# A change to a kernel

A Trainium2 kernel in raw Bass. Each change is traced through the code before it is run; then its result is given, and at the end why.

## The inputs

From the reference program:

~~~python
D_MODEL = 1024
BATCH = 1
SEQ = 512
DEPTH = 1
N_HEADS = 8
HEAD_DIM = 64
ATT_WIDTH = N_HEADS * HEAD_DIM
PATTERNS = ((128, 1), (512, 4), (2048, 16))
SSM_GROUPS = 16
SSM_GROUP_CH = 16
SSM_WIDTH = SSM_GROUPS * SSM_GROUP_CH
SSM_STATE = 64
D_FF = 2048
CONV_W = 3
IN_WIDTH = 3 * ATT_WIDTH + SSM_WIDTH + 2 * D_MODEL
EPS = 1e-6
NEG_INF = -1e30
DEPTH_2 = 2
MIX_WIDTH = D_MODEL
ATTN_HEADS = 8
ATTN_HEAD_DIM = 64
ATTN_DIM = ATTN_HEADS * ATTN_HEAD_DIM
CONV_DIM = D_MODEL // 4
CONV_WIDTH = 3
POOL_WINDOWS = (2, 4, 8, 16)
N_POOL_GROUPS = len(POOL_WINDOWS)
POOL_DIM = D_MODEL // 4
POOL_GD = POOL_DIM // N_POOL_GROUPS
D_FF_2 = 2816
Q_BLOCK = 128
RMS_EPS = 1e-6
SPLIT_SIZES = (ATTN_DIM, ATTN_DIM, ATTN_DIM, CONV_DIM, CONV_DIM, CONV_DIM, POOL_DIM)
IN_PROJ_WIDTH = sum(SPLIT_SIZES)
SPLIT_POINTS = tuple(int(v) for v in np.cumsum(SPLIT_SIZES)[:-1])
_drawn_inputs = setup_inputs
def setup_inputs(seed=0):
    out = dict(first_inputs(seed))
    for name, value in second_inputs(seed + 1).items():
        if name != "x":
            out[name + "_2"] = value
    return out
def setup_inputs(seed=0):
    import zlib
    import numpy as np
    out = dict(_drawn_inputs(seed))
    spreads = {}
    factors = {'g_mix': 8.0,
     'b_gate': 8.0,
     'a_re': 64.0,
     'a_im': 60.408,
     'log_dt': 64.0,
     'b_re': 64.0,
     'b_im': 64.0,
     'c_re': 64.0,
     'c_im': 64.0,
     'b_glu': 8.0,
     'g_ffn': 6.137,
     'b_conv': 8.0}
    for name, (base, spread) in spreads.items():
        noise = np.random.default_rng([zlib.crc32(name.encode()), seed]).standard_normal(out[name].shape)
        drawn = base * np.exp(spread * noise) if base else spread * noise
        out[name] = __import__('jax').numpy.asarray(drawn.astype(out[name].dtype))
    for name, factor in factors.items():
        out[name] = (out[name] * factor).astype(out[name].dtype)
    return out
~~~

## The kernel

This version passes the check below. Parts that the changes do not touch are left out, as marked.

~~~python
from collections import namedtuple
from contextlib import ExitStack
import concourse.bass as bass
from concourse import mybir
F32 = mybir.dt.float32
F32R = mybir.dt.float32r
ALU = mybir.AluOpType
ACT = mybir.ActivationFunctionType
P = 128
T = 512
D = 1024
DC = D // P
# ... lines 13 to 15 left out
TB = T // P
# ... lines 17 to 23 left out
HALF2 = 11
# ... lines 25 to 31 left out
MIX2_IN = 10
# ... lines 33 to 57 left out
NORMS = 3 * LAYERS + 1
# ... lines 59 to 64 left out
        self.eng, self.sem, self.at, self.calls = eng, sem, 0, 0
# ... lines 66 to 74 left out
def program(nc, d):
    ctx = ExitStack()
    with ctx:
        def sb(name, shape, dt=F32):
            return ctx.enter_context(nc.sbuf_tensor(name, shape, dt))
        def sem(name):
            return ctx.enter_context(nc.semaphore(name))
# ... lines 82 to 88 left out
        h_hi = sb("h_hi", [P, HALF2, T], F32R)
        h_lo = sb("h_lo", [P, HALF2 + 1, T], F32R)
# ... lines 91 to 118 left out
        f_sq, gf_sq, f_acc, cross, cross_acc, gf_acc = (slot(n) for n in range(6))
        root_f, inv_f, inv_u, scaled, gf_total, cross_total, grown = (
            slot(11)[:, 128 + 4 * n:132 + 4 * n] for n in range(7))
        totals = slot(11)[:, 144:144 + 2 * TB]
        x_sum = stat[:, 0:TB]
        root_x, inv_x = stat[:, 0:TB], stat[:, TB:2 * TB]
# ... lines 125 to 168 left out
        ada_row = [slot(20)[:, 0:2 * P], slot(20)[:, 2 * P:4 * P], slot(22)]
        gate_sum, shift_sum, gate2_sum = slot(20, 2), slot(18, 4), slot(24, 2)
        x_sq = slots(0, 8)
# ... lines 172 to 179 stand in the diff
        halves = (slice(0, T // 2), slice(T // 2, T))
        half_bank, half_rows = (unit_bank[1], unit_bank[0]), (stat_bank, mix[0])
        sum_bank = (mix[1], *score, unit_bank[0])
        root_last = out_bank[:, TB:2 * TB]
        carry = stat_bank
        x_ux = mix
        group_bank = (*unit_bank, score[1])
# ... lines 187 to 193 stand in the diff
        ada_loaded = [sem(f"ada_loaded{i}") for i in range(DC)]
        second_loaded = [sem(f"second_loaded{i}") for i in range(DC)]
        third_loaded = sem("third_loaded")
# ... lines 197 to 207 left out
        u_full, u_last, totals_ready = sem("u_full"), sem("u_last"), sem("totals_ready")
        x1_sums, x1_root, x1_inverse, x1_spread = (
            sem(n) for n in ("x1_sums", "x1_root", "x1_inverse", "x1_spread"))
        sums_ready, cross_ready, cross_sums, grown_ready, root_ready, inverse_ready, spread_ready, rstd_ready = (
            sem(n) for n in ("sums_ready", "cross_ready", "cross_sums", "grown_ready", "root_ready",
# ... lines 213 to 216 left out
        taken = [sem(f"taken{i}") for i in range(2)]
# ... lines 218 to 226 left out
        fsq_ready = sem("fsq_ready")
# ... lines 228 to 231 left out
        x_ready = sem("x_ready")
# ... lines 233 to 261 left out
            sem(n) for n in ("pool_in", "pool_done", "phi_ready", "conv2_ready", "chi_ready", "cat_ready"))
        vec_step, act_step = sem("vec_step"), sem("act_step")
        pool_step, turn_ready = sem("pool_step"), sem("turn_ready")
        vec_passed = sem("vec_passed")
# ... lines 266 to 271 stand in the diff
            at, n = TABS[name]
            return tabs[:, at + a:at + (n if b is None else b)]
        def as32(ap):
            return ap.bitcast(F32)
# ... lines 276 to 292 left out
        def _(sp_eng):
# ... lines 294 to 423 left out
            for c in (*POOL_SUMS, DC - 1):
                if c in POOL_SUMS:
                    e.wait_ge(x_summed, DC + POOL_SUMS.index(c) + 1)
                else:
                    e.wait_ge(x_ready, DC * (NORMS - 1) + 1)
# ... lines 429 to 431 left out
        def _(e):
# ... lines 433 to 483 left out
            e.sem_inc(turn_ready, 1)
# ... lines 485 to 492 left out
            def grow_x(r):
                e.wait_ge(totals_ready, r + 1)
# ... lines 495 to 497 left out
                if r == 0:
                    e.tensor_tensor(x_sum, scaled, inv_f, ALU.mult).then_inc(grown_ready, 1)
# ... lines 500 to 504 left out
                e.tensor_tensor(x_sum, x_sum, grown, ALU.add).then_inc(grown_ready, 1)
# ... lines 506 to 541 left out
        def _(e):
# ... lines 543 to 586 left out
            def keep_warm(n, bank=score[0]):
                for _ in range(n):
                    e.matmul(bank[:, 0:P], tab("ident"), tab("ident"), start=True, stop=True)
            def token_sums(sums, src, first=True, last=True, blocks=range(TB)):
                for b in blocks:
                    mm = e.matmul(sums[:, b:b + 1], src[:, b * P:(b + 1) * P], tab("ones", 0, 1),
                                  start=first and b == 0, stop=last and b == TB - 1)
                return mm
# ... lines 595 to 605 left out
            def third_high(p, c):
# ... lines 607 to 609 left out
                for w in (w_hi, w_lo):
                    e.matmul(unit_bank[0][:], w[:, 0, c * P:(c + 1) * P], u_hi[:, c, :],
                             start=c == 0 and w is w_hi, stop=False)
            def third_rest(p, early):
                for c in range(early):
                    e.matmul(unit_bank[0][:], w_hi[:, 0, c * P:(c + 1) * P], u_lo[:, c, :], start=False, stop=False)
# ... lines 616 to 639 left out
            def last_unit(r, p, n_k):
# ... lines 641 to 655 left out
                def sums(hf, src, first):
                    for b in (2 * hf, 2 * hf + 1):
                        mm = e.matmul(square_sum[:, b:b + 1], src[:, b * P:(b + 1) * P], tab("ones", 0, 1),
# ... lines 659 to 663 left out
                def sums_of_last(hf):
                    e.wait_ge(half_squared, hf + 1)
                    sums(hf, gf_sq, False).then_inc(half_summed, 1)
# ... lines 667 to 687 left out
                    e.matmul(sum_bank[n][:, halves[1]], tab("ident"), f[:, c, halves[1]], start=False,
                             stop=True).then_inc(x_joined, 1)
            def first_norm():
                def sums():
                    e.wait_ge(cross_ready, 1)
                    token_sums(square_sum, f_acc).then_inc(sums_ready, 1)
                    token_sums(gf_sum, gf_acc).then_inc(cross_sums, 1)
                first_units(FIRST_OF_NORM, {3: sums, 4: lambda: spread(1, inv_f, stat_bank),
                                            6: lambda: spread(2, inv_u, mix[1])})
# ... lines 697 to 713 stand in the diff
            def h_chunk(h0):
                return lambda c: e.wait_ge(h_ready, h0 + c + 1)
            def down(p0, h0, n_k, pairs=DC // 2, joined=None):
# ... lines 717 to 720 left out
                if joined is not None:
                    p = p0 + looped
                    unit(p, 0, from_h, from_h_lo, range(n_k))
                    unit(p, 1, from_h, from_h_lo, range(n_k), bank=joined_bank, begin=joined == 0, end=joined == 1)
            def turn_v(free, free_at, src_sem, src_at, done):
                e.wait_ge(free, free_at)
                e.wait_ge(src_sem, src_at)
                for i in range(TB):
                    mm = e.transpose(out_bank[:, i * P:(i + 1) * P], vT_st[:, i * P:(i + 1) * P], tab("ident"))
                mm.then_inc(done, 1)
            def mixer2(l):
                pm = mix2(l)
                def values(j):
                    J = HEAD_PAIRS * l + j
                    e.wait_ge(v2_ready, J + 1)
                    e.wait_ge(a_ready, 8 * J + 2 * TB)
                    for i in range(TB):
                        for h in range(2):
                            rows = slice(HD * h, HD * h + HD)
                            mm = e.matmul(out_bank[rows, i * P:T], v_nat[:, i, rows],
                                          a_turned[h][:, i * T:(i + 1) * T - i * P], start=i == 0, stop=i == TB - 1)
                    mm.then_inc(pv2_done, 1)
                def head_pair(j):
                    J = HEAD_PAIRS * l + j
                    def z(h):
                        if h == 0:
                            for s in range(2):
                                e.wait_ge(taken[s], pm + 2 * j + 2)
                            e.wait_ge(qk_turned, 64 * (J + 1))
                        for n, b in enumerate(WIDEST_FIRST):
# ... lines 751 to 754 left out
                            if 2 * J + h:
                                e.wait_ge(a_ready, TB * (2 * J + h - 1) + n + 1)
                            e.matmul(z_bank[b][:, 0:(b + 1) * P], q[rows, b * P:(b + 1) * P], k[rows, 0:(b + 1) * P],
                                     start=True, stop=True).then_inc(z_done, 1)
                    def turn_logs(h):
                        for n, b in enumerate(WIDEST_FIRST):
                            e.wait_ge(log_a_ready, 8 * J + TB * h + n + 1)
# ... lines 762 to 765 left out
                    unit(pm + 2 * j + 1, 1, from_u, from_u_lo, range(DC // 2), signal="first", end=False)
# ... lines 767 to 769 left out
                    unit(pm + 2 * j + 1, 1, from_u, from_u_lo, range(DC // 2, DC), first=DC // 2, signal="last", begin=False)
                    in_unit(pm + 2 * j + 2, 0)
                    turn_logs(0)
                    turn_v(o2_taken, J + 1, taken[0], pm + 2 * j + 3, v2_turned)
                    z(1)
                    in_unit(pm + 2 * j + 2, 1)
                    in_unit(pm + 2 * j + 3, 0)
# ... lines 777 to 780 left out
                in_unit(pm + 2 * HEAD_PAIRS + 1, 1)
# ... lines 782 to 790 left out
                with e.Fori(0, DC // 2) as i:
                    unit(pm + MIX2_IN + i, 0, from_h, from_h_lo, EIGHT,
                         before=cat_chunk)
                    unit(pm + MIX2_IN + i, 1, from_h, from_h_lo, EIGHT)
                norm(3 * l + 2, ffn2(l, 1) + 1)
            def ada_part(half, k):
                e.wait_ge((second_loaded if half else ada_loaded)[k], 16)
                for q in range(4):
                    mm = e.matmul(out_bank[32 * q:32 * q + 32, 0:2 * P], c_act[:, k:k + 1].broadcast_to([P, 32]),
# ... lines 800 to 823 left out
            for k in EIGHT:
                ada_part(0, k)
                if k == 3:
                    e.wait_ge(x_added, 1)
                    token_sums(score[1][:, 0:TB], x_sq[:, 0, :]).then_inc(x0_sums, 1)
# ... lines 829 to 1021 left out
            for l in range(LAYERS):
                for s_ffn in range(2):
                    k_norm = 2 * s_ffn
                    for half in range(2):
# ... lines 1026 to 1030 left out
                        with e.Fori(2 - 2 * half, HALF2) as i:
# ... lines 1032 to 1035 left out
                        down(p0 + HALF2, 16 + 44 * l + 22 * s_ffn + HALF2 * half, HALF2, DC // 2 - last,
                             half if r < NORMS - 1 else None)
                    if last:
                        p = p0 + HALF2 + DC // 2 - 1
                        unit(p, 0, from_h, from_h_lo, range(HALF2))
                        last_unit(r, p, HALF2)
                    else:
                        norm(r, (ffn2(l + 1, 0) if s_ffn else mix2(l)) + 1)
# ... lines 1044 to 1046 left out
        def _(e):
# ... lines 1048 to 1050 left out
            def refill(p, s, n=D):
# ... lines 1052 to 1055 left out
                e.activation(w_hi[:, s, 0:n], raw[:, s, 0:n], ACT.Copy).then_inc(hi_ready, 1)
            def square(q, c):
                if c >= 2:
                    e.wait_ge(sq_used, DC * q + c - 1)
                e.activation(sq[:, c % 2, :], x[:, c, :], ACT.Square).then_inc(sq_ready, 1)
            def token_root(out, src):
                e.activation(out, src, ACT.Sqrt, bias=eps[:], scale=1.0 / D).then_inc(root_ready, 1)
            def f_squares(p, s, part, c, g):
                e.wait_ge(taken[s], p + 2)
                settled()
                fc = part[:, bass.ds(c, 1), :].rearrange("p a t -> p (a t)")
                e.activation(f_sq, fc, ACT.Square).then_inc(fsq_ready, 1)
                if g is not None:
                    e.activation(gf_sq, fc, ACT.Square, scale=g(c)).then_inc(fsq_ready, 1)
            def first_high(q, s):
                e.wait_ge(first_loaded[s], 16 * (q + 1))
                e.activation(first_hi[:, s, :], first_raw[:, s, :], ACT.Copy).then_inc(first_hi_ready, 1)
            def norm(r, p, part, g):
                ahead = r < NORMS - 1
                g = g if ahead else None
                def pair(i):
                    for s in range(2):
                        refill(p + i + 1, s, D if r in (2, 5) or r == 0 else RING)
                        f_squares(p + i, s, part, 2 * i + s, g)
# ... lines 1080 to 1088 left out
                f_squares(p, 0, part, DC - 2, g)
                if not ahead:
                    for hf, cs in enumerate(halves):
                        e.wait_ge(half_taken, hf + 1)
                        e.activation(gf_sq[:, cs], part[:, DC - 1, cs], ACT.Square).then_inc(half_squared, 1)
                        at = slice(2 * hf, 2 * hf + 2)
                        e.wait_ge(half_summed, hf + 1)
                        e.activation(root_last[:, at], square_sum[:, at], ACT.Sqrt, bias=eps[:],
                                     scale=1.0 / D).then_inc(half_root, 1)
# ... lines 1098 to 1101 left out
                    for n, c in enumerate(PE_SUMS):
                        e.wait_ge(x_joined, n + 1)
                        e.activation(x[:, c, halves[1]], sum_bank[n][:, halves[1]], ACT.Copy).then_inc(x_copied, 1)
                        if n:
                            store(n - 1)
                    store(len(PE_SUMS) - 1)
                    return
# ... lines 1109 to 1118 stand in the diff
                    e.activation(u_hi[:, c, :], x[:, c, :], ACT.Identity, scale=gain).then_inc(uhi_ready, 1)
# ... lines 1120 to 1126 stand in the diff
                        e.wait_ge(grown_ready, r + 1)
                        token_root(root_u, x_sum)
                refill(p + 1, 1)
                e.wait_ge(spread_ready, 2 * r + 2)
                e.activation(rstd[:], out_bank[:], ACT.Copy).then_inc(rstd_ready, 1)
            def first_norm(p):
                def high(p, s, c):
# ... lines 1134 to 1137 left out
                    e.activation(uc, xc, ACT.Identity, scale=final_gain[:, bass.ds(c, 1)]).then_inc(uhi_ready, 1)
                def squares(p, s, c):
                    high(p, s, c)
                    xc = x[:, bass.ds(c, 1), :].rearrange("p a t -> p (a t)")
                    e.activation(f_sq, xc, ACT.Square).then_inc(fsq_ready, 1)
                    e.activation(gf_sq, xc, ACT.Square, scale=col("g_final", c)).then_inc(fsq_ready, 1)
# ... lines 1144 to 1153 left out
                refill(p + 1, 0)
                squares(p, 0, DC - 2)
                squares(p, 1, DC - 1)
                e.wait_ge(sums_ready, 1)
                token_root(root_f, square_sum)
                e.wait_ge(cross_sums, 1)
                e.activation(totals[:, 0:TB], gf_sum, ACT.Copy).then_inc(totals_ready, 1)
                e.wait_ge(grown_ready, 1)
                token_root(root_u, x_sum)
                refill(p + 1, 1)
                e.wait_ge(spread_ready, 2)
                e.activation(rstd[:], mix[1][:], ACT.Copy).then_inc(rstd_ready, 1)
            def post_gain(r):
                table, at = (cols, COLS["norm_g"][0]) if r % 3 == 2 else (half_g, 0)
                return lambda c: table[:, bass.ds(at + (2 * r - 1) * DC + c, 1)]
# ... lines 1169 to 1181 left out
            for c in range(DC):
                e.activation(x_sq[:, c, :], x[:, c, :], ACT.Square).then_inc(x_squared, 1)
            def take_row(used, m, row):
                e.wait_ge(ada_used, used)
                e.activation(ada_row[m], row, ACT.Copy).then_inc(row_ready, 1)
            e.wait_ge(x0_sums, 1)
            e.activation(root_x, score[1][:, 0:TB], ACT.Sqrt, bias=eps[:], scale=1.0 / D).then_inc(x0_root, 1)
            take_row(DC, 0, out_bank[:, 0:2 * P])
# ... lines 1190 to 1194 left out
            e.activation(third_hi[:], third_raw[:], ACT.Copy).then_inc(hi_ready, 1)
            for c in range(2, 4):
                shifted(0, c)
            take_row(2 * DC, 1, out_bank[:, 0:2 * P])
# ... lines 1199 to 1201 left out
            for s in range(2):
                e.wait_ge(unit_done, s + 1)
                e.activation(us[:, s, :].rearrange("p (s k) -> p s k", s=STRIDE),
                             unit_bank[s].rearrange("p (k s) -> p s k", s=STRIDE), ACT.Copy).then_inc(taken[s], 1)
            def stage_q(bank):
                e.activation(q_st, bank[:], ACT.Copy, scale=-ATT_SCALE).then_inc(taken[0], 1)
            refill(in_pair(0, 1), 0)
            stage_q(group_bank[2])
            for n, bank in enumerate((score[0], *mix, out_bank)):
                e.wait_ge(B_turned, n + 1)
                e.activation(slot(12 + n), bank[:], ACT.Copy).then_inc(B_ready, 1)
            def gate(s, g):
                settled()
                e.activation(gates[:, bass.ds(g, 1), :].rearrange("p a t -> p (a t)"), unit_bank[s][:],
                             ACT.Identity, bias=col("b_gate", g)).then_inc(taken[s], 1)
            def take_out(j):
                e.wait_ge(pv_done, j + 1)
                e.activation(h_hi[:, 7 + j, :], out_bank[:], ACT.Copy).then_inc(ohi_ready, 1)
            def heads(j):
                def exps(n):
# ... lines 1222 to 1224 left out
                    e.activation(nsc[:, h, 0:W], nsc[:, h, 0:W], ACT.Exp, bias=stat[:, n:n + 1],
                                 scale=-1.0).then_inc(p_ready, 1)
                def divide(n):
# ... lines 1228 to 1230 left out
                    e.activation(nsc[:, h, 0:W], nsc[:, h, 0:W], ACT.Identity,
                                 scale=stat[:, 16 + n:17 + n]).then_inc(p_scaled, 1)
                last = j == HEAD_PAIRS - 1
                refill(in_pair(j, 1), 1)
                e.activation(k_st, unit_bank[1][:], ACT.Copy).then_inc(taken[1], 1)
                refill(in_pair(j, 2), 0)
                e.activation(vT_st, unit_bank[0][:], ACT.Copy).then_inc(taken[0], 1)
                if j:
                    take_out(j - 1)
                else:
                    for n, bank in enumerate((*score, *mix)):
                        e.wait_ge(bu_done, n + 1)
                        e.activation(f[:, n, :], bank[:], ACT.Copy).then_inc(bu_ready, 1)
                for n, (p, s) in enumerate(((2, 1), (3, 0), (3, 1), (4, 0))):
# ... lines 1245 to 1247 left out
                    else:
                        e.wait_ge(s_done, 8 * j + 8)
                        stage_q(unit_bank[0])
                    if j == 1 and n in (1, 2):
                        e.wait_ge(k_done, n)
                        e.activation(K_small[0:32, 4 * n - 4:4 * n, :].rearrange("p i n -> p (i n)"),
                                     stat_bank[0:32, :], ACT.Copy).then_inc(k_taken, 1)
                    if last and n in (1, 2):
                        e.wait_ge(y_done, n)
                        e.activation(y_chunk[:, 4 * n - 4:4 * n, :].rearrange("p i k -> p (i k)"), stat_bank[:],
                                     ACT.Copy).then_inc(y_taken, 1)
# ... lines 1259 to 1275 left out
            for m in range(2):
                e.wait_ge(yy_ready, m + 1)
                e.activation(h_hi[:, 5 + m, :].rearrange("p (k s) -> p k s", s=STRIDE),
                             ssm_y[:, m, :].rearrange("p (s k) -> p k s", s=STRIDE), ACT.Copy).then_inc(yhi_ready, 1)
# ... lines 1280 to 1282 left out
            def merge(i, n):
# ... lines 1284 to 1287 left out
                for s in range(2):
# ... lines 1289 to 1291 left out
                    e.activation(u_hi[:, bass.ds(2 * i + s, 1), :].rearrange("p a t -> p (a t)"),
                                 out_bank[:], ACT.Copy).then_inc(mhi_ready, 1)
# ... lines 1294 to 1296 left out
            def squares_along(q, p0, refills):
# ... lines 1298 to 1307 left out
                for hf, cs in enumerate(halves):
# ... lines 1309 to 1312 left out
                    e.activation(sq[:, (DC - 1) % 2, cs], x[:, DC - 1, cs], ACT.Square).then_inc(x_half_squared, 1)
# ... lines 1314 to 1317 left out
            e.activation(root_f, square_sum, ACT.Sqrt, bias=eps[:], scale=1.0 / D).then_inc(x1_root, 1)
# ... lines 1319 to 1327 left out
            for half in range(2):
                p0 = FFN1 + half * FFN1_HALF
                def hidden1(i, first=False):
# ... lines 1331 to 1338 left out
                    e.activation(a_pad[:, 2:T + 2], banks[0][:], ACT.Copy).then_inc(first_taken if first else taken[0], 1)
# ... lines 1340 to 1347 left out
                    e.activation(h_hi[:, bass.ds(i, 1), :].rearrange("p a t -> p (a t)"), ffn_h,
                                 ACT.Copy).then_inc(hhi_ready, 1)
# ... lines 1350 to 1359 left out
            for l in range(LAYERS):
                for s_ffn in range(2):
                    e.preload_act_table_set("silu_and_others")
                    r = 3 * l + 2 * s_ffn + 1
                    for half in range(2):
                        p0 = ffn2(l, s_ffn, half)
                        h0 = 16 + 44 * l + 22 * s_ffn + HALF2 * half
                        def hidden(i, n, ahead=True):
# ... lines 1368 to 1377 left out
                            e.activation(h_hi[:, bass.ds(i, 1), :].rearrange("p a t -> p (a t)"), ffn_h,
                                         ACT.Copy).then_inc(hhi_ready, 1)
# ... lines 1380 to 1395 left out
                    pm = mix2(l)
                    e.preload_act_table_set("natural_log_exp_and_others")
                    refill(pm + 2, 0)
                    def take_out(j):
                        e.wait_ge(pv2_done, HEAD_PAIRS * l + j + 1)
                        settled()
                        e.activation(h_hi[:, j, :], out_bank[:], ACT.Copy).then_inc(ohi2_ready, 1)
                    for j in range(HEAD_PAIRS):
                        J = HEAD_PAIRS * l + j
                        def size(h, n):
                            b = WIDEST_FIRST[n]
                            W = (b + 1) * P
                            e.wait_ge(z_done, 8 * J + TB * h + n + 1)
                            e.activation(softp[:, b, 0:W], z_bank[b][:, 0:W], ACT.Abs).then_inc(act_step, 1)
                        def shrunk(h, n, step):
# ... lines 1411 to 1413 left out
                            e.activation(az, az, ACT.Exp, scale=-1.0).then_inc(act_step, 1)
# ... lines 1415 to 1432 left out
                        def weights(h):
                            if h == 0 and J:
                                e.wait_ge(pv2_done, J)
                            for n, b in enumerate(WIDEST_FIRST):
                                e.wait_ge(log_a_turned, 8 * J + TB * h + n + 1)
# ... lines 1438 to 1450 left out
                    for m in range(2):
                        e.wait_ge(conv2_ready, 2 * l + m + 1)
                        e.activation(h_hi[:, 4 + m, :], cx[:, 2 + m, :], ACT.Copy).then_inc(chi_ready, 1)
                    take_out(HEAD_PAIRS - 1)
                    for m in range(2):
                        e.wait_ge(pool_done, 2 * l + m + 1)
                        settled()
                        e.activation(h_hi[:, 6 + m, :], score[m][:], ACT.Identity,
                                     scale=col("pool_scale", 2 * l + m)).then_inc(phi_ready, 1)
# ... lines 1460 to 1463 left out
        def _(e):
# ... lines 1465 to 1468 left out
            def passed():
                e.sem_inc(vec_passed, 1)
            def flat(ap):
                return ap.rearrange("p a t -> p (a t)")
            for free in (*taken, o_taken, o2_taken):
                e.sem_inc(free, 1)
# ... lines 1475 to 1481 left out
            e.sem_inc(prep_ready, 1)
# ... lines 1483 to 1534 left out
            e.reciprocal(inv_x, root_x).then_inc(x0_inverse, 1)
# ... lines 1536 to 1591 left out
            def take_half(half):
# ... lines 1593 to 1600 left out
                e.sem_inc(mod_ready, 1)
# ... lines 1602 to 1620 left out
            e.sem_inc(B_padded, 1)
# ... lines 1622 to 1678 left out
            def split_out(j):
                e.wait_ge(ohi_ready, j + 1)
                e.tensor_tensor(h_lo[:, j, :], out_bank[:], as32(h_hi[:, 7 + j, :]), ALU.subtract).then_inc(o_taken, 1)
# ... lines 1682 to 1684 left out
            def heads(j):
# ... lines 1686 to 1692 left out
                def weigh(n):
# ... lines 1694 to 1698 left out
                    e.reciprocal(stat[:, 16 + n:17 + n], stat[:, 8 + n:9 + n]).then_inc(p_weighted, 1)
                def take_probs(n):
# ... lines 1701 to 1704 left out
                    e.tensor_copy(pT(h, b).rearrange("p i t -> p (i t)"), mix[h][:, 0:(b + 1) * P]).then_inc(
# ... lines 1706 to 1712 left out
                e.tensor_copy(v_nat.rearrange("p i d -> p (i d)"), out_bank[:]).then_inc(v_ready, 1)
                weigh(0)
                weigh(1)
                for n in range(0, 2 * TB, 2):
# ... lines 1717 to 1728 left out
                    if n >= 4 and j == 0:
                        grow(C_grown, STRIDE + 1, per_state("c_re"), per_state("c_im"), True, (n // 2 - 2,), (4, 6))
                        if n == 6:
                            e.sem_inc(C_ready, 1)
# ... lines 1733 to 1764 left out
            for i in range(DC // 2):
                for s in range(2):
# ... lines 1767 to 1772 left out
                    e.tensor_tensor(slot(25), unit_bank[s][:], g_att, ALU.mult).then_inc(taken[s], 1)
                    e.wait_ge(taken[s], p + 2)
                    e.tensor_tensor(out_bank[:], stat_bank[:], slot(25), ALU.add).then_inc(merged_ready, 1)
# ... lines 1776 to 1792 left out
            for k in range(DC):
                add_ada(k, 64, 2 * DC, ada_shift[k % 3], (*score, *mix), shift_sum)
                if k:
# ... lines 1796 to 1798 left out
                    e.sem_inc(sq_used, 1)
# ... lines 1800 to 1807 left out
            e.reciprocal(inv_f, root_f).then_inc(x1_inverse, 1)
            take_turned(4, 24, score[1])
            amplify(1, "g_ffn", 32)
            e.sem_inc(mod_ready, 1)
# ... lines 1812 to 1822 left out
            e.sem_inc(prep_ready, 1)
            for half in range(2):
                p0 = FFN1 + half * FFN1_HALF
                def hidden1(i, first=False):
# ... lines 1827 to 1842 left out
                    else:
                        e.wait_ge(unit_done, 2 * (p0 + i) + 2)
                        e.tensor_tensor(ffn_h, unit_bank[1][:], ffn_s, ALU.mult).then_inc(taken[1], 1)
# ... lines 1846 to 1850 left out
                if half == 0:
                    for i in range(1, HALF1):
                        for k in range(2 * i - 2, 2 * i if i <= DC // 2 else 2 * i - 2):
                            add_ada(k, 80, 6 * DC, ada_gate[:, k % 4, :], mix, gate2_sum)
                        hidden1(i)
                    take_reduced(4, out_bank, 40, DC)
# ... lines 1857 to 1862 left out
            def last_halves(g):
# ... lines 1864 to 1868 left out
                def inverse(hf):
                    at = slice(2 * hf, 2 * hf + 2)
                    e.wait_ge(half_root, hf + 1)
                    e.reciprocal(inv_f[:, at], root_last[:, at]).then_inc(half_inverse, 1)
                def scale(hf, c, out, done):
# ... lines 1874 to 1879 left out
                for c in range(DC):
# ... lines 1881 to 1884 left out
                    scale(0, c, f[:, c, halves[0]], f_scaled)
                e.wait_ge(half_spread, 2)
                for c in range(DC - 1):
                    scale(1, c, f[:, c, halves[1]], f_scaled if c in POOL_SUMS else t_ready)
                c, cs = DC - 1, halves[1]
                step(e.scalar_tensor_tensor(unit_bank[1][:, cs], f[:, c, cs], g(c), half_rows[1][:, cs], ALU.mult,
                                            ALU.mult))
                e.tensor_tensor(x[:, c, cs], unit_bank[1][:, cs], x[:, c, cs], ALU.add).then_inc(x_ready, 1)
            def norm(r, p, take, part, g, update):
                ahead, crossed = r < NORMS - 1, 0 < r < NORMS - 1
# ... lines 1895 to 1898 left out
                if crossed:
# ... lines 1900 to 1903 left out
                def add_gf(c, out):
                    e.wait_ge(fsq_ready, 2 * (DC * r + c) + 2)
                    step(e.tensor_tensor(out, gf_run, gf_sq, ALU.add))
                def cross_of(c, fc):
                    settled()
                    step(e.scalar_tensor_tensor(cross, row(x, c), g(c), fc, ALU.mult, ALU.mult))
                def add_cross(out):
                    step(e.tensor_tensor(out, cross_run, cross, ALU.add))
# ... lines 1912 to 1921 stand in the diff
                    if direct:
                        cross_of(c, unit_bank[s][:])
                    take(p, s, c)
                    if crossed and not direct:
                        e.wait_ge(taken[s], p + 2)
                        cross_of(c, row(f, c))
                    if crossed:
                        add_cross(cross_run)
                    e.wait_ge(fsq_ready, 2 * DC * r + (2 if ahead else 1) * c + 1)
# ... lines 1931 to 1933 left out
                    e.sem_inc(fsq_added, 1)
                with e.Fori(0, DC // 2 - 1) as i:
                    turn = step.enter(i, 2 * ((2 if crossed else 0) + 1 + ahead))
                    for s in range(2):
                        chunk(p + i, s, 2 * i + s)
                step.at = turn + (DC // 2 - 1) * 2 * ((2 if crossed else 0) + 1 + ahead)
                p = p + DC // 2 - 1
                chunk(p, 0, DC - 2, 2)
                if not ahead:
                    last_halves(g)
                    return
# ... lines 1945 to 1952 stand in the diff
                for c in range(DC):
                    update(c)
                    if c == 5:
                        e.wait_ge(root_ready, 2 * r + 2)
                        e.reciprocal(inv_u, root_u).then_inc(inverse_ready, 1)
# ... lines 1958 to 1962 left out
            def take_x(p, s, c):
                xc = flat(x[:, bass.ds(c, 1), :])
                e.scalar_tensor_tensor(xc, unit_bank[s][:], mod[:, bass.ds(40 + c, 1)], xc, ALU.mult,
                                       ALU.add).then_inc(taken[s], 1)
            def take_f(p, s, c):
                fc = flat(f[:, bass.ds(c, 1), :])
                e.tensor_tensor(fc, unit_bank[s][:], fc, ALU.add).then_inc(taken[s], 1)
            def take_new(p, s, c):
                settled()
                e.tensor_copy(flat(f[:, bass.ds(c, 1), :]), unit_bank[s][:]).then_inc(taken[s], 1)
            def first_norm(p):
# ... lines 1974 to 1977 left out
                def chunk(p, s, c, own=True, final=False):
# ... lines 1979 to 1985 left out
                    e.wait_ge(fsq_ready, 2 * c + 1)
                    step(e.tensor_tensor(f_acc if final else first_f_run, first_f_run, f_sq, ALU.add))
                    e.wait_ge(fsq_ready, 2 * c + 2)
                    step(e.tensor_tensor(gf_acc if final else first_gf_run, first_gf_run, gf_sq, ALU.add))
                    e.sem_inc(cross_ready if final else fsq_added, 1)
# ... lines 1991 to 1999 left out
                e.reciprocal(inv_f, root_f).then_inc(inverse_ready, 1)
                e.wait_ge(spread_ready, 1)
                for c in range(DC):
                    e.scalar_tensor_tensor(x[:, c, :], x[:, c, :], col("g_final", c), stat_bank[:], ALU.mult,
                                           ALU.mult).then_inc(x_ready, 1)
                    if c == 1:
                        e.wait_ge(root_ready, 2)
                        step(e.reciprocal(inv_u, root_u))
                        e.tensor_tensor(inv_u, inv_u, inv_f, ALU.mult).then_inc(inverse_ready, 1)
                e.wait_ge(rstd_ready, 1)
# ... lines 2010 to 2020 stand in the diff
                def f_out(p0, joined):
                    with e.Fori(0, DC // 2 - joined) as i:
                        for s in range(2):
                            e.wait_ge(unit_done, 2 * (p0 + i) + s + 1)
                            take_new(p0 + i, s, 2 * i + s)
                    if joined:
                        p = p0 + DC // 2 - 1
                        e.wait_ge(unit_done, 2 * p + 1)
                        take_new(p, 0, DC - 2)
                        e.wait_ge(unit_done, 2 * p + 2)
                        e.sem_inc(taken[1], 1)
                for s_ffn in range(2):
                    r = 3 * l + 2 * s_ffn + 1
                    for half in range(2):
                        p0 = ffn2(l, s_ffn, half)
                        h0 = 16 + 44 * l + 22 * s_ffn + HALF2 * half
                        def hidden(i, first=False):
                            p, banks = p0 + i, score if first else unit_bank
# ... lines 2039 to 2053 left out
                                            as32(flat(h_hi[:, bass.ds(i, 1), :])), ALU.subtract).then_inc(h_ready, 1)
                        if half == 0:
                            hidden(0, True)
                        with e.Fori(1 - half, HALF2) as i:
# ... lines 2058 to 2064 stand in the diff
                    A, B = padded[:, 0, :], padded[:, 1, :]
                    Z = 16
                    lower, upper = slice(0, 64), slice(64, P)
                    def trailing(dst, src, lag, rows=slice(0, P)):
# ... lines 2069 to 2089 left out
                    def take(p, s, out):
                        e.wait_ge(unit_done, 2 * p + s + 1)
                        e.tensor_tensor(out, unit_bank[s][:], rstd[:], ALU.mult).then_inc(taken[s], 1)
                    def take_q(j):
                        p = pm + 2 * j
                        e.wait_ge(unit_done, 2 * p + 1)
                        e.scalar_tensor_tensor(q_st, unit_bank[0][:], ATT_SCALE, rstd[:], ALU.mult,
                                               ALU.mult).then_inc(taken[0], 1)
                    def split_out(j):
                        e.wait_ge(ohi2_ready, HEAD_PAIRS * l + j + 1)
                        e.tensor_tensor(h_lo[:, j, :], out_bank[:], as32(h_hi[:, j, :]), ALU.subtract).then_inc(o2_taken, 1)
                    def head_pair(j):
                        J = HEAD_PAIRS * l + j
                        last = j == HEAD_PAIRS - 1
                        def keep(h, n):
                            b = WIDEST_FIRST[n]
                            at, W = 8 * J + TB * h + n + 1, (b + 1) * P
# ... lines 2107 to 2109 left out
                        def sum_kept(h, n):
                            b = WIDEST_FIRST[n]
                            at, W = 8 * J + TB * h + n + 1, (b + 1) * P
# ... lines 2113 to 2116 left out
                        def log_weight(h, n):
                            b = WIDEST_FIRST[n]
                            at, W = 8 * J + TB * h + n + 1, (b + 1) * P
# ... lines 2120 to 2137 left out
                        def take_k():
                            take(pm + 2 * j + 2, 1, f[:, HEAD_PAIRS + 1, :] if last else k_st)
# ... lines 2140 to 2142 left out
                        take(pm + 2 * j + 1, 1, f[:, j, :])
# ... lines 2144 to 2146 left out
                        e.tensor_copy(v_nat.rearrange("p i d -> p (i d)"), out_bank[:]).then_inc(v2_ready, 1)
                        if last:
                            take(pm + 2 * j + 2, 0, f[:, HEAD_PAIRS, :])
                        else:
                            e.wait_ge(z_done, 8 * J + 2 * TB)
# ... lines 2152 to 2155 left out
                        take(pm + 2 * j + 3, 0, f[:, HEAD_PAIRS + 2, :] if last else vT_st)
# ... lines 2157 to 2165 left out
                    take(pm + 1, 0, vT_st)
# ... lines 2167 to 2172 left out
                    take(pm + 2 * HEAD_PAIRS + 1, 1, f[:, HEAD_PAIRS + 3, :])
                    e.wait_ge(taken[1], pm + 2 * HEAD_PAIRS + 3)
# ... lines 2175 to 2179 left out
                                        ALU.subtract).then_inc(cat_ready, 1)
                    split_out(HEAD_PAIRS - 1)
                    for m in range(2):
# ... lines 2183 to 2189 stand in the diff
def _cols(v):
    return v.reshape(-1, P).T
def _layout(a):
# ... lines 2193 to 2244 left out
    for l in range(LAYERS):
        for s in range(2):
            pair = np.stack([_tiles(a["ffn_w_gate_2"][l, s]), _tiles(a["ffn_w_up_2"][l, s])], axis=1)
            gu.append(pair.reshape(4 * HALF2, P, D))
# ... lines 2249 to 2271 left out
~~~

## The check

Each version is built for the chip and then run in the instruction-level simulator with its race detector on. The run must end, and the outputs must be finite and agree with the reference within bounds. A version can fail by a data race, a semaphore race, a deadlock, NaN or inf, wrong values, a read of memory that it has not written, or a refusal by the build. The simulator fills memory that was never written with NaN and refuses most reads of bytes that still belong to an earlier tile.

## Change 1, to the kernel above

~~~diff
--- before.py
+++ after.py
@@ -172,8 +172,8 @@
         banks = [ctx.enter_context(nc.psum_tensor(n, [P, T], F32)) for n in
                  ("unit_bank0", "unit_bank1", "stat_bank", "score0", "score1", "mix0", "mix1", "out_bank")]
         unit_bank, stat_bank, score, mix, out_bank = banks[0:2], banks[2], banks[3:5], banks[5:7], banks[7]
-        square_sum, gf_sum, cross_sum = out_bank[:, 0:TB], mix[0][:, 0:TB], mix[0][:, TB:2 * TB]
-        root_u = mix[0][:, 3 * TB:4 * TB]
+        square_sum, gf_sum, cross_sum = (out_bank[:, n * TB:(n + 1) * TB] for n in (0, 1, 2))
+        root_u = out_bank[:, 3 * TB:4 * TB]
         f_run, gf_run, cross_run = score[0][:], score[1][:], mix[0][:]
         first_f_run, first_gf_run = mix[0][:], mix[1][:]
         z_bank = banks[3:7]
@@ -187,7 +187,8 @@
         joined_bank = mix[1]
         def last_bank(r):
             return unit_bank[1] if r % 3 == 2 else joined_bank
-        scaled_bank = (mix[1], unit_bank[1])
+        def scaled_bank(r):
+            return mix[0], (joined_bank if r % 3 == 2 else unit_bank[1])
         consts_loaded = sem("consts_loaded")
         x_loaded = sem("x_loaded")
         cols_loaded, masks_loaded = sem("cols_loaded"), sem("masks_loaded")
@@ -266,6 +267,7 @@
         out_stored = sem("out_stored")
         x_half_taken, x_half_squared = sem("x_half_taken"), sem("x_half_squared")
         f_scaled, x_summed = sem("f_scaled"), sem("x_summed")
+        last_kept = sem("last_kept")
         def col(name, i=0, n=1):
             return cols[:, bass.ds(COLS[name][0] + i, n)]
         def tab(name, a=0, b=None):
@@ -697,17 +699,15 @@
             def norm(r, p):
                 e.wait_ge(fsq_added, (DC - 1) * (r + 1))
                 token_sums(square_sum, f_acc, last=False)
-                keep_warm(3)
                 e.wait_ge(fsq_ready, 2 * DC * r + 2 * (DC - 1) + 1)
                 token_sums(square_sum, f_sq, first=False).then_inc(sums_ready, 1)
-                keep_warm(3)
+                keep_warm(2)
                 spread(2 * r + 1, inv_f, stat_bank)
                 e.wait_ge(cross_ready, r + 1)
                 mm = token_sums(gf_sum, gf_acc)
                 if r:
                     mm = token_sums(cross_sum, cross_acc)
                 mm.then_inc(cross_sums, 1)
-                keep_warm(4)
                 first_units(FIRST_OF_NORM + r, {0: lambda: third_high(p, 0), 1: lambda: third_high(p, 1),
                                                 6: lambda: spread(2 * r + 2, inv_u, out_bank)})
                 third_rest(p, THIRD_EARLY)
@@ -1109,10 +1109,11 @@
                 e.wait_ge(unit_done, 2 * p + 2)
                 e.wait_ge(fsq_added, (DC - 1) * (r + 1))
                 e.activation(f_sq, last_bank(r)[:], ACT.Square).then_inc(fsq_ready, 1)
-                e.wait_ge(taken[1], p + 2)
-                e.activation(gf_sq, part[:, DC - 1, :], ACT.Square, scale=g(DC - 1)).then_inc(fsq_ready, 1)
                 e.wait_ge(sums_ready, r + 1)
                 token_root(root_f, square_sum)
+                e.wait_ge(taken[1], p + 2)
+                e.activation(gf_sq, last_bank(r)[:], ACT.Square, scale=g(DC - 1)).then_inc(fsq_ready, 1)
+                e.activation(f[:, DC - 1, :], last_bank(r)[:], ACT.Copy).then_inc(last_kept, 1)
                 for c in range(DC):
                     e.wait_ge(x_ready, DC * r + c + 1)
                     gain = col("norm_g", 2 * r * DC + c)
@@ -1120,7 +1121,7 @@
                     if c == 0:
                         e.wait_ge(cross_sums, r + 1)
                         n = 2 * TB if r else TB
-                        e.activation(totals[:, 0:n], mix[0][:, 0:n], ACT.Copy).then_inc(totals_ready, 1)
+                        e.activation(totals[:, 0:n], out_bank[:, TB:TB + n], ACT.Copy).then_inc(totals_ready, 1)
                     if c < DC - 2:
                         e.activation(u_all[:, c, :], x[:, c, :], ACT.Identity, scale=gain).then_inc(u_full, 1)
                     if c == 3:
@@ -1912,10 +1913,9 @@
                 def chunk(p, s, c, ahead_of_last=0):
                     if ahead_of_last == 1:
                         e.wait_ge(fsq_ready, 2 * (DC * r + c) + 1)
-                        e.tensor_copy(f[:, c, :], last_bank(r)[:]).then_inc(taken[s], 1)
-                        if crossed:
-                            e.wait_ge(taken[s], p + 2)
-                            cross_of(c, f[:, c, :])
+                        cross_of(c, last_bank(r)[:])
+                        e.sem_inc(taken[s], 1)
+                        add_cross(cross_acc)
                         return
                     e.wait_ge(unit_done, 2 * p + s + 1)
                     direct = crossed and take is take_new
@@ -1945,8 +1945,6 @@
                 chunk(p, 1, DC - 1, 1)
                 e.wait_ge(root_ready, 2 * r + 1)
                 e.reciprocal(inv_f, root_f).then_inc(inverse_ready, 1)
-                if crossed:
-                    add_cross(cross_acc)
                 add_gf(DC - 1, gf_acc)
                 e.sem_inc(cross_ready, 1)
                 e.wait_ge(spread_ready, 2 * r + 1)
@@ -2010,11 +2008,13 @@
             def post_gain(r):
                 table, at = (cols, COLS["norm_g"][0]) if r % 3 == 2 else (half_g, 0)
                 return lambda c: table[:, bass.ds(at + (2 * r - 1) * DC + c, 1)]
-            def post_norm(g):
+            def post_norm(r, g):
                 def update(c):
-                    step(e.scalar_tensor_tensor(scaled_bank[c % 2][:], f[:, c, :], g(c), stat_bank[:], ALU.mult,
-                                                ALU.mult))
-                    e.tensor_tensor(x[:, c, :], scaled_bank[c % 2][:], x[:, c, :], ALU.add).then_inc(x_ready, 1)
+                    out = scaled_bank(r)[c % 2][:]
+                    if c == DC - 1:
+                        e.wait_ge(last_kept, r)
+                    step(e.scalar_tensor_tensor(out, f[:, c, :], g(c), stat_bank[:], ALU.mult, ALU.mult))
+                    e.tensor_tensor(x[:, c, :], out, x[:, c, :], ALU.add).then_inc(x_ready, 1)
                 return update
             first_norm(p0 + HALF1)
             for l in range(LAYERS):
@@ -2058,7 +2058,7 @@
                             hidden(i)
                         if half == 0:
                             f_out(p0 + HALF2, r < NORMS - 1)
-                    norm(r, p0 + HALF2, take_f, f, post_gain(r), post_norm(post_gain(r)))
+                    norm(r, p0 + HALF2, take_f, f, post_gain(r), post_norm(r, post_gain(r)))
                     if s_ffn:
                         continue
                     pm, r = mix2(l), 3 * l + 2
@@ -2183,7 +2183,7 @@
                         e.wait_ge(phi_ready, 2 * l + m + 1)
                         e.scalar_tensor_tensor(h_lo[:, 6 + m, :], score[m][:], col("pool_scale", 2 * l + m),
                                                as32(h_hi[:, 6 + m, :]), ALU.mult, ALU.subtract).then_inc(cat_ready, 1)
-                    norm(r, pm + MIX2_IN, take_new, f, post_gain(r), post_norm(post_gain(r)))
+                    norm(r, pm + MIX2_IN, take_new, f, post_gain(r), post_norm(r, post_gain(r)))
 def _tiles(w):
     K, F = w.shape
     return w.reshape(K // P, P, F // P, P).transpose(2, 1, 0, 3).reshape(F // P, P, K)
~~~

### Trace

1. The hunks, in order.
- Line 172: `gf_sum`, `cross_sum` and `root_u` move from `mix[0]` to `out_bank`. With TB = 4 the columns are `square_sum` 0:4, `gf_sum` 4:8, `cross_sum` 8:12, `root_u` 12:16.
- Line 187: `scaled_bank(r)` gives `mix[0]` for even c. For odd c it gives `mix[1]` when r % 3 == 2, else `unit_bank[1]`.
- Line 266: new semaphore `last_kept`.
- Line 697: TensorE `norm` loses two `keep_warm` calls and shortens a third.
- Line 1109: ScalarE takes `token_root` first, squares `last_bank(r)` into `gf_sq`, then copies it into `f[:, 7, :]` and increments `last_kept`.
- Line 1120: `totals` is copied from `out_bank[:, 4:4+n]`.
- Line 1912: for the last chunk VectorE drops the copy. It runs `cross_of(c, last_bank(r)[:])`, `e.sem_inc(taken[s], 1)`, `add_cross(cross_acc)`.
- Line 1945: the later `add_cross` goes.
- Lines 2010, 2058, 2183: `post_norm(r, g)` waits on `last_kept` at c = 7.

2. Which r reach the changed code? `r = 3*l + 2*s_ffn + 1` and `r = 3*l + 2`. With two layers NORMS = 7, so r runs from 1 to 6. r = 6 returns before the changed parts. For r = 1 to 5 `crossed` is true, so dropping `if crossed` alters nothing. `last_bank` is `mix[1]` for r = 1, 3, 4 and `unit_bank[1]` for r = 2, 5. The odd `scaled_bank` is the other bank of the two in each case, and `mix[0]` is neither. `update` therefore never overwrites the bank that ScalarE still copies.

3. Count of `last_kept`. There is one increment per ScalarE `norm` for r = 1 to 5, none in `first_norm`, and the wait is for r. At r = 1 the value is 1, at r = 3 it is 3, at r = 5 it is 5. The increment rides on the copy, so `update(7)` reads a finished `f[:, 7, :]`.

4. Is there a cycle from the new ScalarE order at r = 1?
- `sums_ready` ≥ 2 needs `fsq_ready` ≥ 16 + 14 + 1 = 31, which comes from the `f_sq` square just before it.
- `taken[1]` needs VectorE's `fsq_ready` ≥ 2·(8 + 7) + 1 = 31, the same increment.
- `add_gf(7)` waits for 32, the `gf_sq` square, which follows `token_root` and `taken[1]`.
No wait depends on something later in its own chain.

5. `square_sum` against the new groups in `out_bank`. The Trainium skill, "PSUM — Partial Sum Buffer", states that a starting matmul clears the written bits of the whole bank on the quadrants it writes and leaves the data, and that two engines on one bank and quadrant collide even at different columns.
- `token_sums(gf_sum, gf_acc)` waits on `cross_ready`. That follows `add_gf(7)`, which waited on `fsq_ready` 32, issued after `root_ready` was consumed by VectorE's `e.wait_ge(root_ready, 2 * r + 1)`. The read of columns 0:4 is finished before TensorE writes again.
- The start of `cross_sum` clears the bits of 4:8, but those sums are complete single matmuls. Blocks 1 to 3 overwrite clear columns.
- `totals[:, 0:8]` receives columns 4:12, gf first and cross second, as before.

6. `root_u` in `out_bank[:, 12:16]`.
- In `norm`, ScalarE writes it after `grown_ready`, which descends from `totals_ready`, so the `totals` copy has completed.
- VectorE reads it after `root_ready` 2r + 2 and increments `inverse_ready` on the reciprocal.
- `spread(2r+2, inv_u, out_bank)` consumes `inv_u` and overwrites the bank. The body of `spread` is left out.
- In `first_norm`, TensorE issues `token_sums(square_sum, f_acc).then_inc(sums_ready, 1)` and then `token_sums(gf_sum, gf_acc).then_inc(cross_sums, 1)` with no wait between them.

7. That pair in `first_norm` needs its own trace. Is ScalarE's read ordered against the second group? The ScalarE lines are:
`e.wait_ge(sums_ready, 1)`
`token_root(root_f, square_sum)`
`e.wait_ge(cross_sums, 1)`
Before the change `gf_sum` was `mix[0][:, 0:4]`, a different bank. Now the four matmuls of `gf_sum` write `out_bank[:, 4:8]` on all 128 partitions right after `sums_ready` becomes 1. At that moment ScalarE is released to read `out_bank[:, 0:4]`. The root waits only on `sums_ready`. The `cross_sums` wait comes after it. TensorE's only wait in `sums()` is `cross_ready` ≥ 1, placed before both groups, and `token_sums` has no wait of its own. No semaphore edge runs in either direction between the TensorE write and the ScalarE read of the same bank and quadrants. The bytes are disjoint, but by the rule in step 5 this is a PSUM bank conflict, and all deciding lines are printed. The diff does not touch `first_norm`.

8. The last chunk of `norm`, briefly. `cross_of(7, last_bank(r))` reads the bank on VectorE after `fsq_ready` 31, so ScalarE's first read is complete. The next line is `e.sem_inc(taken[1], 1)`, issued on its own. Before, the increment rode on the copy by `.then_inc`. The Trainium skill, "PSUM — Partial Sum Buffer", warns that an increment carried by a sequencer instruction fires once earlier work is dispatched, and is no completion signal. The body of `step` is left out, so whether it waits for the instruction to finish before `sem_inc` is not visible. If it does not, ScalarE's `gf_sq` read of `last_bank(r)` overlaps VectorE's read of the same bank. The passing code follows `step(...)` with `sem_inc` elsewhere. It stays as a second, later candidate of the same kind.

9. Reuse of `last_bank(r)` by TensorE. `taken[1]` now rises before ScalarE's two reads. For r = 2 and 5 the bank is `unit_bank[1]`, and its next TensorE writer may rely on `taken[1]`. The work that follows needs `u_hi`, which ScalarE writes after those reads. The waits of `first_units` and `unit` are left out, so this stays undecided, and it would also be a race.

10. `mix[0]` as `scaled_bank` for even c. It holds `cross_run`, last read by `add_cross(cross_acc)` on VectorE, several cross-engine waits before `update(0)`. No other engine touches it in the printed lines, since the sums have left that bank.

11. Operand legality and removed blocks. `cross_of` has one PSUM tensor input. `add_cross` reads `mix[0]` and SBUF `cross`. ScalarE reads PSUM and writes SBUF. `update` keeps one PSUM input per instruction. The removed `keep_warm` calls carry no waits and wrote only `score[0]`. The removed VectorE wait on `taken[s]` guarded a read of `f` that no longer exists. No space is added beyond one semaphore.

12. Weighing. The counts agree, no cycle appears and nothing points to a build refusal. The first fault in program order is step 7. In `first_norm`, the TensorE writes to `out_bank[:, 4:8]` are unordered against ScalarE's Sqrt read of `out_bank[:, 0:4]`, and the ordering is missing on every schedule. The candidates of steps 8 and 9 come later and are of the same kind. The forecast is a data race reported as a PSUM bank conflict.

Verdict before the run: it fails with a data race (chance of passing: 12 in 100).

### Result

The version failed with a data race.

~~~text
PsumBankConflict: PSUM bank conflict (core 0): Activation READ(out_bank) and the earlier PE WRITE(out_bank) both use PSUM bank 7, partitions 0-31, and nothing orders them: the earlier instruction is PE instruction #2672 and engine Activation is only synchronized with PE instructions through #2668.
Prior Instruction I-4273 :  PE Matmult out=[dt.float32@out_bank_set+7:[[512, 128], [1, 1]]] in=[dt.float32@tabs_set+128:[[2048, 128], [1, 1]], dt.float32@arena_set+2944:[[13312, 128], [1, 128]]] start_tensor_calc=False stop_tensor_calc=True tile_size=(128, 128) tile_position=(0, 0)  update:S[cross_sums]++1
Current Instruction I-9284 : ACT Activation wait:S[sums_ready]>=1 out=[dt.float32@arena_set+5760:[[13312, 128], [1, 4]]] in=[dt.float32@out_bank_set:[[512, 128], [1, 4]], dt.float32@eps_set:[[1, 128], [1, 1]], 0.0009765625, 0] func=ActivationFunctionType.Sqrt  update:S[root_ready]++1
~~~

## Trying a fix

Step 7 found this fault. PE #2672 is the `gf_sum` matmul of block 3, writing `out_bank` column 7 and raising `cross_sums`; #2668 raises `sums_ready`, all that the Sqrt I-9284 waits for. That read must also follow `cross_sums`, which PE raises without needing the root.

~~~diff
--- before.py
+++ after.py
@@ -1157,6 +1157,6 @@
                 squares(p, 1, DC - 1)
                 e.wait_ge(sums_ready, 1)
+                e.wait_ge(cross_sums, 1)
                 token_root(root_f, square_sum)
-                e.wait_ge(cross_sums, 1)
                 e.activation(totals[:, 0:TB], gf_sum, ACT.Copy).then_inc(totals_ready, 1)
                 e.wait_ge(grown_ready, 1)
~~~

Both groups now complete before ScalarE reads the bank, and the second start clears written bits, not the data of columns 0:4. PE waits for nothing between the groups, so no cycle forms, and no count changes. In `norm`, `cross_ready` already follows the root. The remaining risk is the early `taken[1]` of steps 8 and 9: `step` likely waits for completion and `first_units` likely waits for `uhi_ready`, but neither body is printed. Chance of passing: 77 in 100.

The patched version passed the check.

The run confirms that waiting for `cross_sums` before the Sqrt orders all of ScalarE's reads of `out_bank` in `first_norm` after both groups, in the simulator only, since the patched version was not run on a chip. This cures the fault. It gives up only the root overlapping the `gf_sum` matmuls, which one shared bank forbids anyway. The forecast's remarks on `step` and `first_units` guess at left-out lines, and the pass does not prove those guesses.

## Why change 1 failed

The deciding rule comes from the Trainium skill, "PSUM — Partial Sum Buffer": two engines that access one bank and quadrant at the same time collide even at disjoint columns, and here nothing orders them apart. Before the change the same lines were safe because `gf_sum` lay in `mix[0]`, another bank than `square_sum`.

A chip would be harmed whenever the accesses overlap: the same page reports status 1004 and wrong data for the reader (not run for this kernel).

The trace in hindsight. Step 7 decided it, with the pair that the message names. Step 10 is false as worded: "No other engine touches it in the printed lines". `z_bank = banks[3:7]` includes `mix[0]`, which TensorE writes in `z` and ScalarE reads in `size`; the claim holds only inside the changed part of `norm`. The counts 31 and 32 recompute correctly.

Step 11's "ScalarE reads PSUM and writes SBUF" is false for the moved `root_u`: `token_root(root_u, x_sum)` writes PSUM, now in `out_bank`, as step 6 itself says. Step 2 inferred two layers, as `LAYERS` is left out. Steps 6, 8 and 9 rested on the left-out bodies of `spread`, `step`, `unit` and `first_units`. The patched version keeps the bare `e.sem_inc(taken[s], 1)` and ScalarE's late reads of `last_bank(r)`, so the checker accepts the candidates of steps 8 and 9; that settles nothing about the chip.

To carry over. When a change moves a named PSUM slice into another bank, check every function that uses the name, unchanged ones included. Each engine's access to the slice, read or write, must be ordered against every other engine's access to that bank and quadrant, even at disjoint columns.
